# A change to a kernel

A Trainium2 kernel in raw Bass. Each change is traced through the code before it is run; then its result is given, and at the end why.

## The inputs

From the reference program:

~~~python
D_MODEL = 2048
BATCH = 1
SEQ = 512
DEPTH = 1
DEC_BATCH = 8
DEC_SEQ = 8
PAST_LEN = 512
PAGE_SIZE = 128
N_ATT_HEADS = 8
ATT_HEAD_DIM = 128
ATT_WIDTH = N_ATT_HEADS * ATT_HEAD_DIM
N_IDX_HEADS = 16
IDX_DIM = 64
TOPK_MAX = 256
N_SSM_HEADS = 16
SSM_HEAD_DIM = 64
SSM_WIDTH = N_SSM_HEADS * SSM_HEAD_DIM
N_SSM_GROUPS = 2
SSM_STATE = 128
CONV_W = 4
CONV_DIM = SSM_WIDTH + 2 * N_SSM_GROUPS * SSM_STATE
SSD_CHUNK = 128
MIX_WIDTH = ATT_WIDTH + SSM_WIDTH
IN_WIDTH = 3 * ATT_WIDTH + N_IDX_HEADS * IDX_DIM + IDX_DIM + N_IDX_HEADS + SSM_WIDTH + CONV_DIM + N_SSM_HEADS
FFN_HIDDEN = -(-8 * D_MODEL // (3 * 256)) * 256
N_BUCKETS = 32
MAX_DISTANCE = 128
NORM_EPS = 1e-6
PROMPT_QBLOCK = 64
SAMPLE_QBLOCK = 1
kernel_name = "hymba_dsa_ssd_decoder_step"
~~~

The reference program's inputs, by name, type and shape:

~~~text
x_prompt: float32 [1, 512, 2048]
x_sample: float32 [8, 8, 2048]
cache_k: float32 [1, 40, 128, 8, 128]
cache_v: float32 [1, 40, 128, 8, 128]
cache_kidx: float32 [1, 40, 128, 64]
state_conv: float32 [1, 8, 3, 1536]
state_ssm: float32 [1, 8, 16, 64, 128]
page_table: int32 [8, 4]
rel_bias: float32 [32, 8]
norm_attn: float32 [1, 2048]
w_in: float32 [1, 2048, 6752]
idx_k_norm: float32 [1, 64]
conv_w: float32 [1, 4, 1536]
conv_b: float32 [1, 1536]
dt_bias: float32 [1, 16]
a_log: float32 [1, 16]
d_skip: float32 [1, 16]
ssm_norm: float32 [1, 1024]
w_out: float32 [1, 2048, 2048]
norm_ffn: float32 [1, 2048]
w_gate: float32 [1, 2048, 5632]
w_up: float32 [1, 2048, 5632]
w_down: float32 [1, 5632, 2048]
norm_final: float32 [2048]
~~~

## The kernel

This version passes the check below. Parts that the changes do not touch are left out, as marked.

~~~python
import math
import numpy as np
import concourse.bass as bass
from concourse import mybir
from contextlib import ExitStack
F32 = mybir.dt.float32
F32R = mybir.dt.float32r
I32 = mybir.dt.int32
ALU = mybir.AluOpType
ACT = mybir.ActivationFunctionType
AX = mybir.AxisListType
P = 128
DM = 2048
KT = DM // P
NP, NB, NQ = 512, 8, 8
NS = NB * NQ
# ... lines 17 to 20 left out
NM, DS = 16, 64
# ... lines 22 to 24 left out
NG = HID // 512
# ... lines 26 to 32 left out
def build(nc, I, O):
    ctx = ExitStack()
    with ctx:
# ... lines 36 to 57 left out
        eps = sb("eps", [P, 1])
# ... lines 59 to 68 left out
        xin = sb("xin", [P, 5, DM], at=spot["XR"][1])
# ... lines 70 to 187 left out
        gfin = sb("gfin", [P, DM], at=spot["hraw1"][1])
        sqy = sb("sqy", [P, 2, 512], at=spot["gs2"][0])
        ssy = sb("ssy", [P, 5, 4], at=spot["sqy"][1])
        rfin = sb("rfin", [P, 12], at=spot["ssy"][1])
        y_out = sb("y_out", [P, 4, DM], at=high)
        y_outs = sb("y_outs", [NS, DM], at=spot["y_out"][1])
        assert spot["rfin"][1] <= spot["gs2"][1]
# ... lines 195 to 210 left out
        names = """p_hi p_lo p_raw p_done e_cp e_add p_silu p_mul h_st x_g x_n x_hi x_lo gf_in y_sq ssy_sum rt_done ya_scaled ry_done y_norm m_hi mix_lo sqf_done ssf_used gate_sc silu_sc hh_done hl_done d_tile
            rfin_done y_scaled y_out bdx_out h_init h_in bias_in qpad_done lg_done nmax expd prob kout
# ... lines 213 to 309 left out
        def given(eng, name):
            b, n = use[name]
            eng.wait_ge(free[b], n + 1)
# ... lines 313 to 321 left out
        G0, NL = 8, NG - 8
        TL, CL = TF + 16 * (NL - 1), CD + 8 * (NL - 1)
# ... lines 324 to 326 left out
        POS = {v: c for c, v in enumerate(seq)}
        ADD = {v: n + 1 for n, v in enumerate(v for v in seq if v[1] in (1, 4, 5, 6))}
        KEEP = {v: n + 1 for n, v in enumerate(v for v in seq if v[1] in (0, 2, 3))}
# ... lines 330 to 343 left out
        def y_tok(t):
            return y_out[:, t, :] if t < 4 else y_outs[:, :]
        @block.sync
        def _(sp):
# ... lines 348 to 404 left out
            given(sp, "bd")
# ... lines 406 to 411 left out
            for p in range(4, 15):
                if p == 6:
                    sp.wait_ge(s["tile_taken"], 9)
                    given(sp, ("sct", 2))
# ... lines 416 to 430 left out
            for g in range(3):
                given(sp, ("tail", g))
# ... lines 433 to 475 left out
            def load_mix(n, lo, hi):
                sp.dma_start(mx[:, lo:hi, :], mixS[lo:hi].rearrange("k p n -> p k n")).then_inc(mx_in[n], 16)
# ... lines 478 to 591 left out
            def down_rows(g, half):
                return lambda dst: [(dst.rearrange("p (k c) -> p k c", c=1024), bass.AP(I["w_down"].tensor, g * (4 * P * DM) + 1024 * half, [[DM, P], [P * DM, 4], [1, 1024]]))]
# ... lines 594 to 639 left out
            for e, q in enumerate(FIRST):
# ... lines 641 to 649 left out
                for j in range(7):
                    load_operand(e, j)
                if e == 0:
                    store_hidden(NPAIR // 2 - 1)
                    load_sums(q)
                    load_weights(q + 1)
                    sp.wait_ge(s["h_st"], 16 * (NPAIR // 2))
                    load_sums(q + 1)
                else:
                    load_weights(q + 1)
                    store_sums(q - 1)
                    next_sums(q - 1)
                for r in range(q + 2, q + 8):
                    load_weights(r)
                    store_sums(r - 2)
                    next_sums(r - 2)
            load_hidden(G0, 0)
            slot_free(NALL - 2)
            to_slot(0, down_rows(G0, 0))
            store_sums(NALL - 2)
            sp.wait_ge(s["p_done"], NPROD - 3)
            for t in range(3):
                for n in range(2):
                    sp.wait_ge(xr_st[n], 16 * (4 + t + 1) + 128)
                sp.dma_start(XD[:, 4 * t:4 * t + 4, :], xrS[4 * t:4 * t + 4].rearrange("k p n -> p k n")).then_inc(xd_in[t], 16)
            sp.wait_ge(xr_st[0], 16 * 16)
            sp.dma_start(XD[:, 12:14, :], xrS[12:14].rearrange("k p n -> p k n")).then_inc(xd_in[3], 16)
            slot_free(NALL - 1)
            to_slot(1, down_rows(G0, 1))
            sp.wait_ge(s["p_done"], NPROD)
            load_hidden(G0 + 1, 1)
            store_sums(NALL - 1)
            sp.wait_ge(xr_st[1], 16 * 16)
            sp.dma_start(XD[:, 14:16, :], xrS[14:16].rearrange("k p n -> p k n")).then_inc(xd_in[3], 16)
            sp.dma_start(gfin[:, :], I["norm_final"].partition_broadcast(P)).then_inc(s["gf_in"], 16)
            sp.wait_ge(s["w_lo"], CD + 4)
            to_slot(0, down_rows(G0 + 1, 0))
            sp.wait_ge(s["w_lo"], CD + 8)
            to_slot(1, down_rows(G0 + 1, 1))
            for g in range(2, NL):
                sp.wait_ge(s["hl_done"], 4 * g - 4)
                load_hidden(G0 + g, g % 2)
                for d in range(2):
# ... lines 693 to 700 stand in the diff
        def upper(act, c, raw, half, w=P):
            if not (isinstance(c, int) and c < 2):
                act.wait_ge(s["w_used"], c - 1)
            nc.scalar.copy(WH[:, half, :, 0:w], raw[:, 8 * half:8 * half + 8, :]).then_inc(s["w_hi"], 1)
        def lower(pool, c, raw, half, w=P):
            pool.wait_ge(s["w_hi"], c + 1)
            nc.gpsimd.tensor_tensor(WL[:, half, :, 0:w], raw[:, 8 * half:8 * half + 8, :], WH[:, half, :, 0:w].bitcast(F32), ALU.subtract).then_inc(s["w_lo"], 1)
        def w_down_half(pslot, h):
            return WRAW[:, 2 * pslot:2 * pslot + 2, :].rearrange("p s c -> p (s c)").rearrange("p (k c) -> p k c", c=1024)[:, :, 256 * h:256 * h + 256]
        def as_down(w, half):
            return w[:, half, :, :].rearrange("p (k t) c -> p k (t c)", t=2)
        def upper_p(act, c, h, f, down, slot=None):
            if slot == 3:
                nc.scalar.copy(W3[:, 0, :, :], raw_pair((1, 0)[f % 2], h // 2)[:, 8 * (h % 2):8 * (h % 2) + 8, :]).then_inc(s["w_hi"], 1)
                return
            act.wait_ge(s["w_used"], c - 1)
            if slot is not None:
                nc.scalar.copy(WH[:, slot, :, :], raw_pair((1, 0)[f % 2], h // 2)[:, 8 * (h % 2):8 * (h % 2) + 8, :]).then_inc(s["w_hi"], 1)
            elif down:
                nc.scalar.copy(as_down(WH, h % 2), w_down_half((1, 0)[f % 2], h)).then_inc(s["w_hi"], 1)
            else:
                nc.scalar.copy(WH[:, h % 2, :, :], raw_pair((1, 0)[f % 2], h // 2)[:, 8 * (h % 2):8 * (h % 2) + 8, :]).then_inc(s["w_hi"], 1)
        def lower_p(pool, c, h, f, down, slot=None):
            pool.wait_ge(s["w_hi"], c + 1)
            if slot == 3:
                nc.gpsimd.tensor_tensor(W3[:, 1, :, :], raw_pair((1, 0)[f % 2], h // 2)[:, 8 * (h % 2):8 * (h % 2) + 8, :], W3[:, 0, :, :].bitcast(F32), ALU.subtract).then_inc(s["w_lo"], 1)
            elif slot is not None:
                nc.gpsimd.tensor_tensor(WL[:, slot, :, :], raw_pair((1, 0)[f % 2], h // 2)[:, 8 * (h % 2):8 * (h % 2) + 8, :], WH[:, slot, :, :].bitcast(F32), ALU.subtract).then_inc(s["w_lo"], 1)
            elif down:
                nc.gpsimd.tensor_tensor(as_down(WL, h % 2), w_down_half((1, 0)[f % 2], h), as_down(WH, h % 2).bitcast(F32), ALU.subtract).then_inc(s["w_lo"], 1)
            else:
                nc.gpsimd.tensor_tensor(WL[:, h % 2, :, :], raw_pair((1, 0)[f % 2], h // 2)[:, 8 * (h % 2):8 * (h % 2) + 8, :], WH[:, h % 2, :, :].bitcast(F32), ALU.subtract).then_inc(s["w_lo"], 1)
        def upper8(act, c, raw, half):
            act.wait_ge(s["w_used"], c - 1)
            nc.scalar.copy(WH[:, half, :, :], raw).then_inc(s["w_hi"], 1)
        def lower8(pool, c, raw, half):
            pool.wait_ge(s["w_hi"], c + 1)
            nc.gpsimd.tensor_tensor(WL[:, half, :, :], raw, WH[:, half, :, :].bitcast(F32), ALU.subtract).then_inc(s["w_lo"], 1)
        raw_side = WRAW[:, 0, 0:KT * 112].rearrange("p (k c) -> p k c", c=112)
        def raw_pair(pslot, j):
            return WRAW[:, 2 * pslot:2 * pslot + 2, :].rearrange("p s (k c) -> p (s k c)", c=P).rearrange("p (k c) -> p k c", c=256)[:, :, j * P:(j + 1) * P]
        def w_high(r):
            return W3[:, 0, :, :] if r == 1 else WH[:, r // 2, :, :]
# ... lines 744 to 757 left out
        def _(pool):
# ... lines 759 to 776 left out
            with pool.Fori(0, NL) as g:
# ... lines 778 to 795 left out
        def _(pe):
# ... lines 797 to 867 left out
            def prompt_scores(hp, t):
                if hp == 0 and t == 1:
                    given(pe, "ki0")
                    given(pe, "ki1")
# ... lines 872 to 885 left out
            def cached_scores(p):
                if p == 0:
                    pe.wait_ge(s["qis_done"], 4)
                given(pe, ("kcT", p))
# ... lines 890 to 894 left out
            def combine(b):
# ... lines 896 to 898 left out
                given(pe, ("ss", b))
# ... lines 900 to 1213 left out
                        for wt, m in ((WH, 0), (WH, 1), (WL, 0)):
                            for h in range(2):
                                last = mm(G[(slot + t) % 2][:, h, 0:HALF], wt[:, half, 2 * k + t, :], hid[:, m, k, h * HALF:(h + 1) * HALF],
                                          start=(k == 0 and wt is WH and m == 0), stop=(k == 3 and wt is WL))
                    last.then_inc(s["w_used"] if t else s["d_tile"], 1)
            def seventh(c, q, j, r, up):
                out = F[up][:, BANK[j], 0:HALF]
                wh, wl, act = w_high(r), w_low(r), xo[OPERANDS[j]]
                pe.wait_ge(s["p_lo"], c + 1)
                if j == 0 and q >= 2:
                    pe.wait_ge(s["e_add"], ADD[q - 2, 6])
                if j in (2, 4, 5):
                    pe.wait_ge(s["e_cp"], KEEP[q, {2: 0, 4: 2, 5: 3}[j]])
                if j == 6:
                    pe.wait_ge(s["e_add"], ADD[q, 4])
                for k in range(8):
                    for wt, m in ((wh, 0), (wh, 1), (wl, 0)):
                        last = mm(out, wt[:, k, :], act[:, m, k, :], start=(j in (0, 1, 3) and k == 0 and wt is wh and m == 0), stop=(k == 7 and wt is wl), skip_group_check=True)
                last.then_inc(s["p_done"], 1)
            for c, (q, j) in enumerate(seq):
                if c == 0:
                    pe.wait_ge(s["tile_taken"], T3 + KT)
                if c < 7:
                    pe.wait_ge(s["x_lo"], c + 1)
                if c == 4:
                    norm_sum()
                if q in FIRST:
                    pe.wait_ge(s["x_lo"], 7 * FIRST.index(q) + 7 + j + 1)
                seventh(c, q, j, c % 3, q % 2)
            def group_pe(g, b, after=None):
                pe.wait_ge(s["hl_done"], 4 * g + 4)
                for h in range(8):
                    down_half(8 * g + (CD + h), h % 2, 16 * g + (TF + 2 * h), 2 * h, H[b])
                    if after:
                        after(h)
            group_pe(0, 0)
            group_pe(NL - 2, 1)
            def back(m):
                pe.wait_ge(s["tile_taken"], TL + 4 * m + 4)
                for t in range(5):
                    name = ("y", m, t)
                    rows = P if t < 4 else NS
                    claim(pe, name)
# ... lines 1257 to 1263 stand in the diff
            copy, actv = nc.scalar.copy, nc.scalar.activation
            act.dma_start(ident[:, :], I["ident"]).then_inc(s["id_in"], 16)
            act.dma_start(WRAW[:, 0, 0:KT * 112], I["w_side"]).then_inc(w_in[0], 32)
            act.dma_start(g_attn[:, :], I["norm_attn"]).then_inc(s["g_in"], 16)
            def token_squares(t):
                rows = P if t < 4 else NS
                act.wait_ge(x_in[t], 16)
                if t:
                    act.wait_ge(s["ssx_done"], t)
                actv(WRAW[0:rows, 1, :], xin[0:rows, t, :], ACT.Square, accum_out=ssx[0:rows, t:t + 1]).then_inc(s["ssx_done"], 1)
            for n in range(0, 20, 2):
                t, c = n // 4, n % 4
                rows = P if t < 4 else NS
                wait(act, ("x", n))
                ins = copy(XR[:, 4 * c:4 * c + 4, t * P:t * P + rows], bank(("x", n))[:, 0:4 * rows].rearrange("p (a b) -> p a b", a=4))
                taken(ins, ("x", n))
                if n == 10:
                    act.wait_ge(w_in[0], 32)
                    for h in range(2):
                        upper(act, h, raw_side, h, 112)
            act.wait_ge(s["g_in"], 16)
            for k in range(KT):
                if k % 4 == 0:
                    act.wait_ge(free[k // 4], 5)
                actv(AH[:, k, :], XR[:, k, :], ACT.Copy, scale=g_attn[:, k:k + 1]).then_inc(s["a_hi"], 1)
            def hi(c):
                p, j, h = (c + 2) // 4, (c - 2) % 4 // 2, c % 2
                if (c - 2) % 4 == 0:
                    act.wait_ge(w_in[p % 2], 16 * (p // 2 + 2) if p % 2 == 0 else 16 * (p // 2 + 1))
                upper(act, c, raw_pair(p % 2, j), h)
            token_squares(0)
            hi(2)
            for t in range(1, 4):
                token_squares(t)
            hi(3)
            token_squares(4)
            act.wait_ge(s["init"], 3)
            act.wait_ge(s["ssx_done"], 5)
            actv(ssx[:, 5:9], ssx[:, 0:4], ACT.Sqrt, bias=eps[:, :], scale=1.0 / DM).then_inc(s["ssx_rt"], 1)
            actv(ssx[0:NS, 9:10], ssx[0:NS, 4:5], ACT.Sqrt, bias=eps[0:NS, :], scale=1.0 / DM).then_inc(s["ssx_rt"], 1)
            hi(4)
            flat = rstd[:, :, :].rearrange("p a b -> p (a b)")
            wait(act, "ss0")
# ... lines 1307 to 1309 left out
            for c in range(5, 8):
                hi(c)
# ... lines 1312 to 1325 left out
            actv(small[:, 8:13], small[:, 0:5], ACT.Sqrt, bias=eps[:, :], scale=1.0 / DI).then_inc(s["ki_rt"], 1)
            act.wait_ge(s["c_in"], 16 * NCONST)
            actv(dvec[:, 2:3], dvec[:, 1:2], ACT.Exp).then_inc(s["dt_a"], 1)
            hi(8)
            act.wait_ge(s["dt_b"], 1)
            actv(dtmp[:, 2, :], dtmp[:, 1, :], ACT.Exp).then_inc(s["dt_a"], 1)
            act.wait_ge(s["dt_b"], 2)
            actv(dtmp[:, 3, :], dtmp[:, 3, :], ACT.Ln).then_inc(s["dt_a"], 1)
            hi(9)
            act.wait_ge(s["dt_b"], 3)
            actv(da[:, 2, :], da[:, 2, :], ACT.Exp).then_inc(s["dt_a"], 1)
            hi(10)
            hi(11)
# ... lines 1339 to 1347 left out
            for c in range(12, 19):
                hi(c)
            n = 0
            act.wait_ge(s["da_st"], 1)
            for z in range(8):
                hi(19 + 2 * z)
                for t in (1, 2, 3):
                    for e in range(2):
# ... lines 1356 to 1359 left out
                        ins = actv(rl[:, n % 2, 0:(t + 1) * P], bank(name)[:, 0:(t + 1) * P], ACT.Relu)
                        taken(ins, name)
                        n += 1
                hi(20 + 2 * z)
                if z % 2 == 0:
# ... lines 1365 to 1369 left out
                    for b in (z, z + 1):
# ... lines 1371 to 1373 left out
                        ins = actv(rl[:, 2 + b % 2, :], bank(("ss", b))[:, :], ACT.Relu)
                        taken(ins, ("ss", b))
                act.wait_ge(s["tile_taken"], z + 10)
                actv(ev[:, z % 2, :, :], ev[:, z % 2, :, :], ACT.Silu).then_inc(s["ev_silu"], 1)
                act.wait_ge(s["ev_silu"], z + 1)
                act.dma_start(zS[z], ev[:, z % 2, :, :].rearrange("p a b -> p (a b)")).then_inc(ev_st[z % 2], 16)
            for g in range(2):
                wait(act, f"new{g}")
                act.wait_ge(s["rl_used"], n + g - 1)
                ins = actv(rl[0:NS, g, :], bank(f"new{g}")[0:NS, :], ACT.Relu)
# ... lines 1384 to 1387 left out
            def first_tap(m):
# ... lines 1389 to 1393 left out
                actv(flat[:, 0:NP], cb[:, j, 0:NP], ACT.Identity, scale=convw[:, m, 0:1], bias=convw[:, m, 4:5])
                actv(flat[:, NP:NT].rearrange("p (b t) -> p b t", b=NB), cs[:, j, :, 0:NQ], ACT.Identity, scale=convw[:, m, 0:1], bias=convw[:, m, 4:5]).then_inc(s["tap0"], 1)
            def conv_silu(m):
                act.wait_ge(s["cv_done"], m + 1)
                actv(ev[:, m % 2, :, :], ev[:, m % 2, :, :], ACT.Silu).then_inc(s["cv_silu"], 1)
                act.wait_ge(s["cv_silu"], m + 1)
                act.dma_start(xcS[m], ev[:, m % 2, :, :].rearrange("p a b -> p (a b)")).then_inc(ev_st[m % 2], 16)
            for m in range(-1, 12):
                if m < 11:
                    hi(37 + 2 * m)
                if m < 10:
                    hi(38 + 2 * m)
# ... lines 1406 to 1421 left out
            for g in range(2):
                given(act, ("tail", g))
# ... lines 1424 to 1433 left out
            def exp_logits(i, t):
# ... lines 1435 to 1437 left out
                actv(v, v, ACT.Exp, bias=stat[:, 0, t:t + 1], accum_out=stat[:, 1, t:t + 1]).then_inc(s["expd"], 1)
            def exp_decay(i, n):
                act.wait_ge(s["seg"], 10 * i + (n - 9))
                rows = P if n < 8 else NS
                actv(ex[0:rows, n % 2, 0:rows], ex[0:rows, n % 2, 0:rows], ACT.Exp).then_inc(s["exd"], 1)
# ... lines 1443 to 1469 left out
            def turn_act(i, att=True, units=True, mamba=True, nxt=True):
# ... lines 1471 to 1484 left out
                actv(ea[:, :], ea[:, :], ACT.Exp).then_inc(s["ea_done"], 1)
                for e in range(2):
                    ins = actv(elt[:, e, :].rearrange("p (c j) -> p c j", j=1), abc[:, e, 0:NP].rearrange("p (c j) -> p c j", j=P)[:, :, P - 1:P], ACT.Exp)
# ... lines 1488 to 1539 left out
                    act.wait_ge(s["vout"], 32 * a)
                    act.wait_ge(s["mixa"], 16 * a)
                evac_tokens(i, "vtok", vtok)
                def probs(t):
                    if t >= 2:
                        twait(act, f"pv{t - 2}", i)
                    evac(i, f"pt{t}", pt[:, t % 2, 0:(t + 1) * P], bank(f"pt{t}")[:, 0:(t + 1) * P])
                def outputs(t):
                    evac(i, f"pv{t}", attT[:, t * P:(t + 1) * P], bank(f"pv{t}")[:, 0:P])
                probs(0)
                exp_logits(i, 4)
                if not units:
                    actv(stat[:, 2, 7:8], eps[:, 0:1], ACT.Sqrt)
                probs(1)
                outputs(0)
                probs(2)
                outputs(1)
                store_tokens(a, "vtok", vtok, s["vout"], None, "v")
                probs(3)
                twait(act, "pts", i)
                ttaken(copy(kcaT[:, 0, :], bank("pts")[:, :]), "pts")
                twait(act, "fin", i)
                copy(ptn[:, :], bank("fin")[0:NS, P:2 * P])
                if later:
                    act.wait_ge(s["finout"], 16 * a)
                evac(i, "fin", fin, bank("fin")[:, 0:P])
                outputs(2)
                if not units:
                    act.wait_ge(s["ssy_done"], 1)
                    for h in range(2):
                        actv(rstd[:, h, :], G[(T3 + 1) % 2][:, h, 0:HALF], ACT.Sqrt, bias=eps[:, :], scale=1.0 / (NM * DS)).then_inc(s["ssy_taken"], 1)
                    hi_p(C3 + 1, 2, 0, 1)
                outputs(3)
                tgiven(act, "fin", i)
                act.dma_start(bass.AP(O["ssm_prompt"].tensor, a * (P * P), [[P, P], [1, P]]), fin).then_inc(s["finout"], 16)
                act.wait_ge(s["y_done"], i)
                act.dma_start(bass.AP(mixS.tensor, a * (P * NT) + 8 * P * NT, [[NT, P], [1, NT]]), xs[:, :]).then_inc(s["ymix"], 16)
                evac(i, "ats", attT[:, NP:NT].rearrange("p (m c q) -> p m c q", m=2, c=4),
                     bank("ats")[:, 0:P].rearrange("p (c m q) -> p m c q", c=4, m=4)[:, 0:2, :, :])
                tgiven(act, "ats", i)
                act.dma_start(bass.AP(mixS.tensor, a * (P * NT), [[NT, P], [1, NT]]), attT[:, :]).then_inc(s["mixa"], 16)
            turn_act(0, att=False, mamba=False)
            turn_act(1)
            for i in range(2, 7):
# ... lines 1584 to 1591 stand in the diff
                        act.wait_ge(s["y_sq"], n - 1)
                    actv(sqy[0:rows, n % 2, :], bank(("y", m, t))[0:rows, :], ACT.Square, accum_out=ssy[0:rows, t, m:m + 1]).then_inc(s["y_sq"], 1)
            mix_high(7)
            act.wait_ge(s["lg_done"], 5 * 7 + 5)
            hi_p(C3 + 2, ATT_FIRST[2], 0, 3)
            mix_high(8)
            hi_p(C3 + 3, ATT_FIRST[3], 0, 1)
            for j in range(9, KT):
                mix_high(j)
            def squares(n):
                act.wait_ge(s["tile_taken"], T3 + n + 1)
                if n >= 2:
                    act.wait_ge(s["ssf_used"], n - 1)
                actv(sqf[:, n % 2, :], xt[:, n % 2, :], ACT.Square).then_inc(s["sqf_done"], 1)
                act.dma_start(xrS[n], xt[:, n % 2, :]).then_inc(xr_st[n % 2], 16)
            def weigh_x(n):
                act.wait_ge(s["tile_taken"], T3 + n + 1)
                actv(XR[:, n, :], xt[:, n % 2, :], ACT.Copy, scale=gains[:, n:n + 1]).then_inc(s["x_g"], 1)
            def x_high(name, src):
                copy(xo[name][:, 0, :, :], src).then_inc(s["x_hi"], 1)
            def cast(c, q, j, r, up):
                if c in (0, 2):
                    act.wait_ge(s["w_used"], C3 + 31 + c // 2)
                elif c > 2:
                    act.wait_ge(s["p_done"], c - 2)
                if j == 0:
                    act.wait_ge(w_ld[up], 16 * (q - up) + 160)
                if j >= 2 and j < 6:
                    act.wait_ge(s["p_raw"], RAW[q, ("second", "sum", "difference", "fourth")[j - 2]])
                copy(w_high(r), operand(up, j, r)).then_inc(s["p_hi"], 1)
            def keep(q, j, up):
                n = {0: 0, 2: 1, 3: 2}[j]
                act.wait_ge(s["p_done"], POS[q, j] + 1)
                if q:
                    act.wait_ge(s["e_add"], ADD[q - 1, (1, 5, 4)[n]])
                copy(kept[:, n, :], F[up][:, BANK[j], 0:HALF]).then_inc(s["e_cp"], 1)
            def gates(p):
                for t in range(2):
                    act.wait_ge(s["gate_sc"], 2 * p + t + 1)
                    actv(gs2[:, t, :], gs2[:, t, :], ACT.Silu).then_inc(s["p_silu"], 1)
            def window(c):
                q1, j1 = seq[c - 1]
                if j1 in (0, 2, 3):
                    keep(q1, j1, q1 % 2)
# ... lines 1636 to 1670 left out
            x_high("t4", x_part(1, 0))
            cast(6, 0, 6, 0, 0)
            for h in range(2):
                wait(act, f"ssf{h}")
                taken(actv(rstd[:, h, :], bank(f"ssf{h}")[:, 0:HALF], ACT.Sqrt, bias=eps[:, :], scale=1.0 / DM), f"ssf{h}")
            def turn_high(e, n):
                j = n + 4
                if 0 <= j < 7:
                    act.wait_ge(op_in[j], 16 * e + OP_BASE[j] + 16)
                    copy(xo[OPERANDS[j]][:, 0, :, :], x_raw[OPERANDS[j]][:, :, :]).then_inc(s["x_hi"], 1)
            for c in range(5, NPROD):
                window(c)
                if c % 14 == 9 and c // 14 < NPAIR // 2:
                    gates(c // 14)
                for e, q in enumerate(FIRST):
                    turn_high(e, c - 7 * q)
            def upper_d(g, h):
                c, f = 8 * g + (CD + h), h // 4
                if h % 4 == 0:
                    act.wait_ge(w_ld[f], 32 * g + (128 + 16 * NALL + 32))
                if isinstance(g, int) and g == 0 and h < 2:
                    act.wait_ge(s["p_done"], NPROD - 2 + 2 * h)
                upper_p(act, c, h % 4, f, True)
            def high_hidden(g, b, j):
                if j == 0:
                    act.wait_ge(hr_in[b], 8 * (g - b) + 16)
                    if isinstance(g, int) and g < 2:
                        act.wait_ge(s["p_done"], NPROD - 5 if g == 0 else NPROD)
                    else:
                        act.wait_ge(s["w_used"], 8 * g + (CD - 8))
                copy(H[b][:, 0, j, :], hraw[b][:, j, :]).then_inc(s["hh_done"], 1)
            def group_act(g, b, more=True, after=None):
                for h in range(8):
                    upper_d(g, h)
                    if more and 2 <= h < 6:
                        high_hidden(g + 1, 1 - b, h - 2)
                    if after:
                        after(h)
            for j in range(4):
                high_hidden(0, 0, j)
            group_act(0, 0)
            group_act(NL - 2, 1)
            def finish_sums(h):
# ... lines 1714 to 1731 stand in the diff
            chained = [0]
            def link(ins):
                chained[0] += 1
                ins.then_inc(s["chain"], 1)
                dve.wait_ge(s["chain"], chained[0])
            nc.vector.memset(ones[:, :], 1.0).then_inc(s["init"], 1)
            nc.vector.memset(eps[:, :], EPS).then_inc(s["init"], 1)
            nc.vector.memset(tokd[:, :, :, :], 0.0).then_inc(s["init"], 1)
            for n in range(1, 20, 2):
                t, c = n // 4, n % 4
                rows = P if t < 4 else NS
                wait(dve, ("x", n))
                taken(cp(XR[:, 4 * c:4 * c + 4, t * P:t * P + rows], bank(("x", n))[:, 0:4 * rows].rearrange("p (a b) -> p a b", a=4)), ("x", n))
            for k in range(KT):
                if k % 4 == 0:
                    dve.wait_ge(free[k // 4], 5)
                dve.wait_ge(s["a_hi"], k + 1)
                stt(AL[:, k, :], XR[:, k, :], g_attn[:, k:k + 1], AH[:, k, :].bitcast(F32), ALU.mult, ALU.subtract).then_inc(s["a_lo"], 1)
            dve.wait_ge(s["ssx_rt"], 2)
            nc.vector.reciprocal(ssx[:, 0:4], ssx[:, 5:9]).then_inc(s["ssx_inv"], 1)
            nc.vector.reciprocal(ssx[0:NS, 4:5], ssx[0:NS, 9:10]).then_inc(s["ssx_inv"], 1)
            dve.wait_ge(s["id_in"], 16)
            dve.wait_ge(s["ssx_inv"], 2)
            tt(diag[:, 0:4, :], ident[:, :].rearrange("p (t n) -> p t n", t=1).to_broadcast([P, 4, P]),
               ssx[:, 0:4].rearrange("p (t n) -> p t n", n=1).to_broadcast([P, 4, P]), ALU.mult).then_inc(s["diag_done"], 1)
            ts_(diag[0:NS, 4, 0:NS], ident[0:NS, 0:NS], ssx[0:NS, 4:5], None, ALU.mult).then_inc(s["diag_done"], 1)
            dve.wait_ge(s["x_store"], 16)
            nc.vector.memset(kwt[:, :, :], 0.0).then_inc(s["init"], 1)
            for h in range(2):
                given(dve, f"ss{h}")
            dve.wait_ge(s["w_used"], 2)
            ins = tt(kwd[:, :].rearrange("p (a b) -> p a b", a=2), G[0][0:112, :, 0:HALF], rstd[0:112, :, :], ALU.mult)
            ins.then_inc(s["tile_taken"], 1)
            def take_qi(h):
                dve.wait_ge(s["w_used"], 2 * h + 4)
                ins = tt(qi2[:, h, :].rearrange("p (a b) -> p a b", a=2), G[(h + 1) % 2][:, :, 0:HALF], rstd[:, :, :], ALU.mult)
                ins.then_inc(s["tile_taken"], 1)
            take_qi(0)
            given(dve, "kw0")
            given(dve, "kw1")
            link(nc.vector.memset(small[:, 0:8], 0.0))
            link(tt(kin[:, :, 0, :], kwt[:, :, 0:DI], kwt[:, :, 0:DI], ALU.mult))
            nc.vector.reduce_sum(small[:, 0:5], kin[:, :, 0, :], AX.X).then_inc(s["ki_ms"], 1)
            link(cp(wtok[:, :, :], kwt[:, :, 64:80]))
            dve.wait_ge(s["ki_rt"], 1)
            link(nc.vector.reciprocal(small[:, 0:5], small[:, 8:13]))
# ... lines 1778 to 1783 left out
            link(ts_(dvec[:, 3:4], dvec[:, 2:3], -1.0, None, ALU.mult))
            link(ts_(dtmp[:, 0, :], dtmp[:, 0, :], dvec[:, 0:1], None, ALU.add))
# ... lines 1786 to 1788 left out
            ts_(dtmp[:, 3, :], dtmp[:, 2, :], 1.0, None, ALU.add).then_inc(s["dt_b"], 1)
            dve.wait_ge(s["dt_b"], 2)
            link(ts_(da[:, 1, :], dtmp[:, 2, :], 1.0, None, ALU.add))
            link(nc.vector.reciprocal(da[:, 0, :], da[:, 1, :]))
# ... lines 1793 to 1797 left out
            link(ts_(dtmp[:, 0, :], da[:, 0, :], dvec[:, 3:4], None, ALU.mult))
# ... lines 1799 to 1802 left out
            for lo, hi, n in ((0, NP, P), (NP, NT, NQ)):
                v = da[:, 1, lo:hi].rearrange("p (c j) -> p c j", j=n)
                last = tt(da[:, 2, lo:hi].rearrange("p (c j) -> p c j", j=n), v[:, :, n - 1:n].to_broadcast([NM, (hi - lo) // n, n]), v, ALU.subtract)
# ... lines 1806 to 1826 left out
            given(dve, ("tok", 1))
            given(dve, ("tok", 2))
# ... lines 1829 to 1832 left out
            for z in range(8):
                for t in (1, 2, 3):
                    for e in range(2):
# ... lines 1836 to 1838 left out
                        given(dve, ("score", z, t, e))
# ... lines 1840 to 1843 left out
                        else:
                            ts_(dst, src, wtok[:, t, h:h + 1], None, ALU.mult).then_inc(s["rl_used"], 1)
# ... lines 1846 to 1855 left out
            for g in range(2):
                given(dve, f"new{g}")
# ... lines 1858 to 1898 left out
            def pick_largest(r, lo, hi, finish=False):
# ... lines 1900 to 1906 left out
                for i in range(lo, hi):
# ... lines 1908 to 1910 left out
                if finish:
# ... lines 1912 to 1914 left out
                    link(ts_(g_, src, thr, None, ALU.is_gt, ALU.add, accum_out=cnt))
                    link(ts_(need, cnt, -1.0, float(k), ALU.mult, ALU.add))
                    link(ts_(e_, src, thr, None, ALU.is_equal))
# ... lines 1918 to 1920 left out
                    ts_(dst, g_, 1.0, BIG, ALU.subtract, ALU.mult).then_inc(s["topk"], 1)
                    dve.wait_ge(s["topk"], r + 1)
            given(dve, ("sct", 2))
# ... lines 1924 to 1928 left out
            for m in range(12):
                take_xbc(m)
                if m == 3:
# ... lines 1932 to 1934 left out
                    given(dve, "nperm")
# ... lines 1936 to 1945 left out
            for m in range(3):
                given(dve, ("tail", m))
# ... lines 1948 to 1963 left out
            def logits(i, t):
# ... lines 1965 to 1974 left out
                nc.vector.reduce_max(stat[:, 0, t:t + 1], v, AX.X, negate=True).then_inc(s["nmax"], 1)
            def normal(i, t):
# ... lines 1977 to 1979 left out
                la(nc.vector.reciprocal(stat[:, 2, t:t + 1], stat[:, 1, t:t + 1]))
                ts_(v, v, stat[:, 2, t:t + 1], None, ALU.mult).then_inc(s["prob"], 1)
            def seg(i, n):
                c, e = n // 2, n % 2
                rows = P if c < 4 else NS
                ts_(ex[0:rows, e, 0:rows], abc[0:rows, e, c * P:c * P + rows], colb[0:rows, c, 1, e:e + 1], 0.0, ALU.subtract, ALU.min).then_inc(s["seg"], 1)
# ... lines 1986 to 1993 left out
            def take_y(i, c):
                name = f"y{c}" if c < 4 else "ys"
                lo, hi = (c * P, (c + 1) * P) if c < 4 else (NP, NT)
                twait(dve, name, i)
                if c:
                    tt(ea[:, lo:hi], ea[:, lo:hi], bank(name)[:, P:P + hi - lo], ALU.mult)
                ttaken(stt(xs[:, lo:hi], xs[:, lo:hi], dcol[:, :], bank(name)[:, 0:hi - lo], ALU.mult, ALU.add), name)
# ... lines 2001 to 2003 left out
            def turn_dve(i, att=True, units=True, mamba=True):
# ... lines 2005 to 2054 left out
                for c in range(1, 4):
                    for e in range(2):
                        lo, hi = e * DS, (e + 1) * DS
                        ins = stt(hT[:, c, lo:hi], hT[:, c - 1, lo:hi], elt[:, e, c:c + 1], bank("su")[:, c * P + lo:c * P + hi], ALU.mult, ALU.add)
# ... lines 2059 to 2077 left out
                nc.vector.reduce_max(stat[:, 0, 4:5], lgs[:, :], AX.X, negate=True).then_inc(s["nmax"], 1)
# ... lines 2079 to 2102 left out
                if not units:
                    dve.wait_ge(s["ssy_taken"], 2)
                    nc.vector.reciprocal(rstd[:, 0, :], rstd[:, 0, :])
                twait(dve, "pvs", i)
                la(ts_(attS[:, :], bank("pvs")[:, 0:P], hmask[:, 0:1], None, ALU.mult))
# ... lines 2108 to 2111 left out
                if not units:
                    nc.vector.reciprocal(rstd[:, 1, :], rstd[:, 1, :]).then_inc(s["ry_done"], 1)
# ... lines 2114 to 2272 left out
            for c in range(5, NPROD):
                q1, j1 = seq[c - 1]
                if c + 2 < NPROD:
                    q2, j2 = seq[c + 2]
                    prepare(c + 2, q2, j2, (c + 2) % 3, q2 % 2, lambda: gather(q1, j1, q1 % 2))
                    if j2 == 5 and q2 % 2 == 0 and 0 < q2 <= 32:
                        sums(q2 // 2 - 1)
                    if c in (6, 7):
                        given(dve, f"ssf{c - 6}")
                        nc.vector.reciprocal(rstd[:, c - 6, :], rstd[:, c - 6, :]).then_inc(s["ry_done"], 1)
                    if q2 % 2 and q2 < NPAIR and j2 in (3, 4, 5):
                        for t in ((0,), (1,), (0, 1))[j2 - 3]:
                            scale_gate(q2 // 2, t, j2 == 5)
                else:
                    if c == NPROD - 1:
                        for j in range(4):
                            low_hidden(0, 0, j)
                    gather(q1, j1, q1 % 2)
                for e, q in enumerate(FIRST):
                    turn_low(e, c - 7 * q)
            gather(NALL - 1, 6, 1)
            dve.wait_ge(xr_st[0], 16 * 16)
            nc.vector.memset(ssy[:, :, :], 1.0)
            nc.vector.memset(rfin[:, :], 1.0).then_inc(s["rt_done"], 1)
            def take_down(g, n):
                if n % 2:
                    dve.wait_ge(s["w_used"], 8 * g + (CD + n // 2 + 1))
                else:
                    dve.wait_ge(s["d_tile"], 8 * g + (n // 2 + 1))
                if isinstance(g, int) and g == 0 and n % 4 == 0:
                    dve.wait_ge(xd_in[n // 4], 32 if n == 12 else 16)
                tt(two(XD[:, n, :]), G[n % 2][:, :, 0:HALF], two(XD[:, n, :]), ALU.add).then_inc(s["tile_taken"], 1)
            def group_dve(g, b, more=True, after=None):
                for n in range(KT):
                    take_down(g, n)
                    if more and 6 <= n < 10:
                        low_hidden(g + 1, 1 - b, n - 6)
                    if after:
                        after(n)
            def take_back(m, t):
                name = ("y", m, t)
                rows = P if t < 4 else NS
                dve.wait_ge(s["y_sq"], 5 * m + t + 1)
                taken(tt(y_tok(t)[:, 512 * m:512 * m + 512], bank(name)[0:rows, :], gfin[0:rows, 512 * m:512 * m + 512], ALU.mult), name)
            group_dve(0, 0)
            group_dve(NL - 2, 1)
# ... lines 2319 to 2340 stand in the diff
        return rel
    return min(16 + int(math.log(rel / 16) / math.log(8) * 16), 31)
def kernel(**inputs):
    import concourse.bacc as _bacc
    from concourse.bass_utils import run_bass_kernel_spmd as _run
    f = np.float32
    nc = _bacc.Bacc("TRN2", target_bir_lowering=False, num_devices=1)
    a = dict(inputs)
    arrays = {"x_prompt": a["x_prompt"][0], "x_sample": a["x_sample"].reshape(NS, DM), "w_in": a["w_in"][0],
              "w_side": np.concatenate([a["w_in"][0][:, KI0:KI0 + 96], a["w_in"][0][:, DT0:DT0 + 16]], axis=1).reshape(KT, P, 112).transpose(1, 0, 2).reshape(P, KT * 112),
              "conv": np.concatenate([a["conv_w"][0].reshape(4, 12, P), a["conv_b"][0].reshape(1, 12, P)]).transpose(2, 1, 0),
              "norm_attn": a["norm_attn"][0].reshape(KT, P).T, "idx_k_norm": a["idx_k_norm"][0],
              "cache_kidx": a["cache_kidx"][0].reshape(-1, DI), "state_conv": a["state_conv"][0].reshape(24, CONV),
              "page_table": a["page_table"].reshape(-1), "rel_bias": a["rel_bias"],
              "dt_bias": a["dt_bias"][0], "a_log": a["a_log"][0], "d_skip": a["d_skip"][0], "ssm_norm": a["ssm_norm"][0].reshape(8, P).T, "norm_ffn": a["norm_ffn"][0].reshape(KT, P).T, "norm_final": a["norm_final"],
              "w_out": a["w_out"][0], "w_gate": a["w_gate"][0], "w_up": a["w_up"][0], "w_down": a["w_down"][0],
              "cache_k": a["cache_k"][0].reshape(-1, QKV), "cache_v": a["cache_v"][0].reshape(-1, QKV), "state_ssm": a["state_ssm"][0].reshape(-1, P)}
    onehot = np.zeros((32, REL), f)
    for j in range(REL):
        onehot[bucket(255 - j), j] += 1
        onehot[31, j] -= 1
    row = np.arange(P)
    tok = np.arange(NS)
    later = row[None, :] > row[:, None]
    place = 32 * (tok // NQ % 4) + NQ * (tok // (4 * NQ)) + tok % NQ
    sel = np.zeros((P, NB, P), f)
    for b in range(NB):
        sel[row, b, place[b * NQ + row % NQ]] = 1
    decode_mask = np.zeros((P, NS), f)
    row_half = np.zeros((P, 2), f)
    row_half[place, tok // (4 * NQ)] = 1
    same = (tok[:, None] // NQ == tok[None, :] // NQ)
    decode_mask[place] = np.where(same & (tok[None, :] <= tok[:, None]), f(0), f(MASKED))
    arrays |= {"ident": np.eye(P, dtype=f), "onehot": onehot, "select_row": sel,
               "causal_score": np.where(later, f(MASKED), f(0)).astype(f), "causal_logit": np.where(later, f(-BIG), f(0)).astype(f),
               "causal_T": np.triu(np.ones((P, P), f)), "decode_T": (same & (tok[None, :] >= tok[:, None])).astype(f),
               "own_sequence": (tok[:, None] // NQ == np.arange(NB)[None, :]).astype(f),
               "decode_mask": decode_mask, "row_half": row_half, "row_of_token": (place[:, None] == row[None, :]).astype(f)}
    arrays = {f"in_{k}": np.ascontiguousarray(v) for k, v in arrays.items()}
    I = {k[3:]: nc.dram_tensor(k, v.shape, mybir.dt.from_np(v.dtype), kind="ExternalInput").ap() for k, v in arrays.items()}
    outs = {"y_prompt": (NP, DM), "y_sample": (NS, DM), "kidx_prompt": (NP, DI), "kidx_sample": (NS, DI), "conv_prompt": (3, CONV), "conv_sample": (24, CONV),
            "k_prompt": (NP, QKV), "v_prompt": (NP, QKV), "k_sample": (NS, QKV), "v_sample": (NS, QKV),
            "ssm_prompt": (NM * DS, P), "ssm_sample": (NB * NM * DS, P)}
    O = {k: nc.dram_tensor(k, v, F32, kind="ExternalOutput").ap() for k, v in outs.items()}
    build(nc, I, O)
    r = _run(nc, [arrays], core_ids=[0]).results[0]
    shapes = (("y_prompt", (1, NP, DM)), ("y_sample", (NB, NQ, DM)), ("k_prompt", (1, 1, NP, NH, DH)), ("v_prompt", (1, 1, NP, NH, DH)),
# ... lines 2388 to 2391 left out
~~~

## The check

Each version is built for the chip and then run in the instruction-level simulator with its race detector on. The run must end, and the outputs must be finite and agree with the reference within bounds. A version can fail by a data race, a semaphore race, a deadlock, NaN or inf, wrong values, a read of memory that it has not written, or a refusal by the build. The simulator fills memory that was never written with NaN and refuses most reads of bytes that still belong to an earlier tile. The race detector takes semaphore waits and drains, with what follows from them, as order. Queue order serves between TensorE's matmuls and transposes, except in the row-tile case below; on another engine it does not order a compute instruction's write after an earlier compute instruction's read, whatever the distance. It also counts as data races, when nothing orders them, two engines on one PSUM bank and 32-partition quadrant, reads included; two matmuls from different row tiles of one tiling mode into one bank and quadrant; and two Pool instructions in which different Q7 cores both read or both write the same 16 partitions, the cores being counted from each operand's start partition. A wait on an engine's compute instruction covers its earlier compute instructions. Most reads of SBUF or PSUM bytes last written under another tensor's name are refused, padding included.

## Change 1, to the kernel above

~~~diff
--- before.py
+++ after.py
@@ -693,8 +693,8 @@
                     sp.wait_ge(s["w_lo"], CD + 8 * g + 4 * d - 4)
                     to_slot(d, down_rows(G0 + g, d))
             sp.wait_ge(s["tail_out"], 32)
-            for n, t in enumerate((0, 2, 1, 3, 4)):
-                sp.wait_ge(s["ya_scaled" if t in (2, 3) else "y_scaled"], (1, 2, 1, 2, 3)[t])
+            for n, t in enumerate((0, 1, 2, 4, 3)):
+                sp.wait_ge(s["ya_scaled" if t in (1, 3) else "y_scaled"], (1, 1, 2, 2, 3)[t])
                 src = y_tok(t)
                 sp.dma_start(O["y_prompt"][t * P:(t + 1) * P, :] if t < 4 else O["y_sample"], src).then_inc(s["y_out"], 16)
             sp.wait_ge(s["y_out"], 80)
@@ -1257,7 +1257,7 @@
                     for j in range(4):
                         last = tr(bank(name)[0:rows, j * P:(j + 1) * P], XD[:, 4 * m + j, t * P:t * P + rows], ident[:, :])
                     made(last, name)
-            group_pe(NL - 1, 0, lambda h: back((h - 3) // 2) if h in (3, 5, 7) else None)
+            group_pe(NL - 1, 0, lambda h: back((h - 2) // 2) if h in (2, 4, 6) else None)
             back(3)
         @block.scalar
         def _(act):
@@ -1584,8 +1584,8 @@
                 turn_act(i)
             turn_act(7, nxt=False)
             turn_act(8, units=False)
-            def token_sums(m):
-                for t in range(5):
+            def token_sums(m, ts=range(5)):
+                for t in ts:
                     n, rows = 5 * m + t, P if t < 4 else NS
                     wait(act, ("y", m, t))
                     if n >= 2:
@@ -1714,18 +1714,22 @@
                 if h == 1:
                     act.wait_ge(s["rt_done"], 1)
                     actv(rfin[:, 10:11], rfin[:, 11:12], ACT.Sqrt, bias=eps[:, :]).then_inc(s["rt_done"], 1)
-                if h in (5, 7):
-                    token_sums((h - 5) // 2)
-            group_act(NL - 1, 0, False, finish_sums)
-            token_sums(2)
-            token_sums(3)
-            act.wait_ge(s["ssy_sum"], 1)
-            actv(rfin[:, 5:10], rfin[:, 0:5], ACT.Sqrt, bias=eps[:, :], scale=1.0 / DM).then_inc(s["rt_done"], 1)
-            act.wait_ge(s["rfin_done"], 1)
-            for t in (2, 3):
+                if h in (4, 6):
+                    token_sums((h - 4) // 2)
+            def scale_rows(t):
+                act.wait_ge(s["rfin_done"], 1 if t < 2 else 2)
                 for m in range(4):
                     given(act, ("y", m, t))
                 actv(y_tok(t), y_tok(t), ACT.Copy, scale=rfin[:, t:t + 1]).then_inc(s["ya_scaled"], 1)
+            group_act(NL - 1, 0, False, finish_sums)
+            token_sums(2)
+            for n, (ts, lo, hi) in enumerate((((0, 1, 2), 0, 2), ((3, 4), 2, 5))):
+                token_sums(3, ts)
+                if n:
+                    scale_rows(1)
+                act.wait_ge(s["ssy_sum"], n + 1)
+                actv(rfin[:, 5 + lo:5 + hi], rfin[:, lo:hi], ACT.Sqrt, bias=eps[:, :], scale=1.0 / DM).then_inc(s["rt_done"], 1)
+            scale_rows(3)
         @block.vector
         def _(dve):
             ts_, tt, stt, cp = nc.vector.tensor_scalar, nc.vector.tensor_tensor, nc.vector.scalar_tensor_tensor, nc.vector.tensor_copy
@@ -2319,22 +2323,31 @@
             def finish_rows(n):
                 if n == 7:
                     dve.wait_ge(s["gf_in"], 16)
-                if n in (7, 11, 15):
+                if n in (6, 10, 14):
                     for t in range(5):
                         take_back(n // 4 - 1, t)
+            def row_sums(lo, hi):
+                dve.wait_ge(s["y_sq"], 15 + hi)
+                nc.vector.reduce_sum(rfin[:, lo:hi], ssy[:, lo:hi, :], AX.X).then_inc(s["ssy_sum"], 1)
+            def row_scales(n, lo, hi, own_ts):
+                dve.wait_ge(s["rt_done"], n + 3)
+                nc.vector.reciprocal(rfin[:, lo:hi], rfin[:, 5 + lo:5 + hi]).then_inc(s["rfin_done"], 1)
+                dve.wait_ge(s["rfin_done"], n + 1)
+                for t in own_ts:
+                    rows = P if t < 4 else NS
+                    for m in range(4):
+                        given(dve, ("y", m, t))
+                    ts_(y_tok(t), y_tok(t), rfin[0:rows, t:t + 1], None, ALU.mult).then_inc(s["y_scaled"], 1)
             group_dve(NL - 1, 0, False, finish_rows)
-            for t in range(5):
-                take_back(3, t)
-            dve.wait_ge(s["y_sq"], 20)
-            nc.vector.reduce_sum(rfin[:, 0:5], ssy[:, :, :], AX.X).then_inc(s["ssy_sum"], 1)
-            dve.wait_ge(s["rt_done"], 3)
-            nc.vector.reciprocal(rfin[:, 0:5], rfin[:, 5:10]).then_inc(s["rfin_done"], 1)
-            dve.wait_ge(s["rfin_done"], 1)
-            for t in (0, 1, 4):
-                rows = P if t < 4 else NS
-                for m in range(4):
-                    given(dve, ("y", m, t))
-                ts_(y_tok(t), y_tok(t), rfin[0:rows, t:t + 1], None, ALU.mult).then_inc(s["y_scaled"], 1)
+            take_back(3, 0)
+            take_back(3, 1)
+            row_sums(0, 2)
+            take_back(3, 2)
+            row_scales(0, 0, 2, (0,))
+            take_back(3, 3)
+            take_back(3, 4)
+            row_sums(2, 5)
+            row_scales(1, 2, 5, (2, 4))
 def bucket(rel):
     rel = max(rel, 0)
     if rel < 16:
~~~

### Trace

1. The diff, hunk by hunk.
 - sync: final stores run t = 0, 1, 2, 4, 3, waiting on `ya_scaled` for t in (1, 3) and on `y_scaled` otherwise, values (1,1,2,2,3)[t].
 - PE: `back(0..2)` is called after halves h = 2, 4, 6 of the last down group, not after 3, 5, 7. It fills PSUM banks ("y", m, t).
 - ACT: `token_sums` takes a list of tokens. Buffers are `sqy` and `ssy`, semaphore `y_sq`.
 - ACT: sums move to h = 4, 6. `scale_rows` is new. The final Sqrt is split over `rfin` columns 5:7 and 7:10. Semaphores are `ssy_sum`, `rt_done`, `rfin_done`, `ya_scaled`.
 - DVE: `take_back` moves to n = 6, 10, 14. `row_sums` and `row_scales` split the reduction, reciprocal and scaling.

2. Store counts. DVE scales t = 0, then 2, 4, so `y_scaled` is 1, 2, 3. ACT scales t = 1, then 3, so `ya_scaled` is 1, 2. Sync waits 1 for t=0, ya 1 for t=1, 2 for t=2, 3 for t=4 and ya 2 for t=3. Each wait covers the tile stored, and five stores give 80. These agree.

3. Sqrt handshake. `rt_done` receives 1 from the DVE memset, 2 from ACT at h = 1, then 3 and 4 from the two Sqrts. `row_scales(0,...)` waits n+3 = 3 and `row_scales(1,...)` waits 4. `ssy_sum` reaches 1 after columns 0:2 and 2 after 2:5, and ACT waits n+1. `scale_rows(1)` waits `rfin_done` 1, while `scale_rows(3)` waits 2. All of these match.

4. Are the squares complete before each reduction? `y_sq` counts 5*m + t + 1. For m = 3, t = 1 it is 17 = 15 + 2, and the last is 20 = 15 + 5. `dve.wait_ge(s["y_sq"], 15 + hi)` covers both. The first reciprocal writes `rfin` 0:2, which the first Sqrt read earlier; the wait on `rt_done` 3 orders that. The second works on separate columns.

5. Now the moved `back` calls. In the last group, `down_half` h produces tiles 2h and 2h+1. Its first tile increments `d_tile`, its second `w_used` (`last.then_inc(s["w_used"] if t else s["d_tile"], 1)`). After h = 2, PE has issued tiles 0..5 only. `back(0)` waits `tile_taken` >= TL + 4, so DVE must have taken tiles 0..3. Those come from halves 0 and 1, so this wait is met.

6. How many banks can the y tiles use? The down tiles are `G[(slot + t) % 2][:, h, 0:HALF]` with two tiles of two halves. DVE writes a 2-by-HALF result over NT = 576 columns, so HALF is 288. Two halves are 2304 bytes, more than one 2 KiB bank, and one matmul output must lie in one bank. G therefore occupies four banks. The Trainium skill (PSUM) gives eight banks per partition. A y tile of `4*P` fp32 columns fills a whole bank. While halves of the last group are still to come, G keeps its four, so at most four banks remain for y. The x transposes, five uses each over `free[0..3]`, fit the same split. The table itself is in left-out lines, but the count does not need it.

7. `back(0)` loops t = 0..4 with `claim(pe, name)` before each, so five tiles go through at most four banks. Some tile among them must reuse the bank of an earlier y(0, t'), with four in rotation y(0,4) after y(0,0). The body of `claim` is left out; its partner `given` waits on `free[b]`, the count that `taken` raises. For y, `taken` stands only in `take_back`, on DVE. If `claim` did not wait, PE would overwrite a bank still being read, so it must wait for `take_back(0, 0)` or another of them.

8. When does DVE reach `take_back(0, 0)`? `finish_rows(n)` is the `after` call, run after `take_down(g, n)`, and now acts at n = 6. `take_down(g, 6)` is even, so it waits `d_tile` >= 8g + (6//2 + 1) = 8g + 4. That fourth increment of the group belongs to `down_half` h = 3. PE issues it only after `after(2)`, that is after `back(0)` returns.

9. Could the old placement have had the same cycle? Before, `back(0)` followed h = 3, with tiles 0..7 issued. DVE acted at n = 7, whose wait is `w_used` >= 8g + CD + 4, met by h = 3. All needed tiles preceded `back(0)` on PE. Now DVE moved one tile (7 to 6) while PE moved one half (two tiles, 7 to 5). Tile 6 falls on the wrong side.

10. Does ACT open the cycle? At h = 4, `upper_d` waits `w_used` >= c - 1 = 8g + CD + 3, met by halves 0..2. `token_sums(0)` squares y(0,0) and the other tiles made, then waits at the tile PE cannot claim. It raises `y_sq` but never `free`. `lower` work on Pool for half 3 supplies weights only. Nothing outside DVE releases the bank.

11. A middle case confirms the pattern: `back(1)` after h = 4 has tiles to 9, while DVE takes m = 1 after n = 10, which needs half 5. `back(2)` after h = 6 has tiles to 13, and DVE needs tile 14. The same cycle stands at each. `back(3)` follows all halves and would be fine.

12. New operands: `rfin[:, lo:hi]` and `ssy[:, lo:hi, :]` are SBUF fp32 and were set to 1.0 by memsets. In `scale_rows`, `y_tok(t)` for t = 1, 3 is written by `take_back` and guarded by `given`. No fault is seen there.

13. Weighing: the tail arithmetic is sound. The early `back(0)` makes PE wait for a y bank that DVE frees only after tile 6, whose matmuls stand behind that wait on PE. This holds on every schedule, before any output is finished. The forecast is a deadlock in the last down group; the remaining doubt is the left-out bank table and `claim`.

Verdict before the run: it deadlocks (chance of passing: 5 in 100).

### Result

The version deadlocked.

~~~text
DeadlockException: Deadlock detected!
simulate(): machine quiescent with 21 timeline(s) still parked — deadlock:
  core 0 I-24075: parked on SemWait { wait: SyncWait { sync_type: semaphore, id: 251, ant_name: Some("free0"), wait_mode: sem_ge_imm, wait_value: Some(147), wait_reg: None }, receive_overhead_ns: 29 }
  core 0 I-28178: parked on SemWait { wait: SyncWait { sync_type: semaphore, id: 247, ant_name: Some("full0"), wait_mode: sem_ge_imm, wait_value: Some(148), wait_reg: None }, receive_overhead_ns: 4 }
  core 0 I-33492: parked on SemWait { wait: SyncWait { sync_type: semaphore, id: 128, ant_name: Some("d_tile"), wait_mode: sem_ge_imm, wait_value: Some(20), wait_reg: None }, receive_overhead_ns: 7 }
[cut]
~~~

## Trying a fix

Steps 7 and 8: PE likely waits at "free0" 147, ACT at "full0" 148, DVE at "d_tile" 20 = 8*2 + 4 (message cut). Take-backs after n = 5, 9, 13 keep PE's earlier `back`. The `gf_in` wait at n = 7 now follows `gfin`'s first read; move it too.

~~~diff
--- before.py
+++ after.py
@@ -2322,7 +2322,7 @@
             group_dve(NL - 2, 1)
             def finish_rows(n):
-                if n == 7:
+                if n == 5:
                     dve.wait_ge(s["gf_in"], 16)
-                if n in (6, 10, 14):
+                if n in (5, 9, 13):
                     for t in range(5):
                         take_back(n // 4 - 1, t)
~~~

Tiles 5, 9 and 13 are the last ones of halves 2, 4 and 6, which PE issues before each early `back`, and `n // 4 - 1` still gives 0, 1, 2. ACT's sums follow `upper_d` 4 and 6, which need only halves 0..2 and 0..4. The `gf_in` wait again precedes the first read. The remaining risk is the left-out address table: `y_out` is written two tiles earlier than in the original. A pass is likely. Chance of passing: 88 in 100.

The patched version passed the check.

The pass confirms that takes after n = 5, 9 and 13 clear the cycle; the patched version was not run on a chip. The patch cures it and gives up no part of the change, though DVE now takes tile 6 after five y tiles. The forecast's "need only halves 0..2" is too narrow: `upper_d` 4 also waits on `w_ld[f]`. The moved `gf_in` wait was not tested alone, so its need is not proven by the run.

## Why change 1 failed

The rule comes from the code: a wait cannot be met when its increment stands behind a wait that depends on it. Before the change, the last tile that DVE needed before each early `take_back` belonged to a half that PE issued before the matching `back`.

The second point has its own rule: a wait for a load, or another wait from which its completion follows, has to stand before the first read of the loaded bytes. DVE's wait on `gf_in` orders the load of `gfin`, so it moves with the first `take_back`.

A chip would hang as well: these are real semaphore waits, and the Trainium skill (Debugging Trainium Hangs) lists an unsatisfiable set of waits as a cause.

The trace in hindsight. The forecast of a deadlock was right, and step 8 decided it. Step 13 says too much with "before any output is finished": `turn_act` issues the `ssm_prompt` stores earlier, and only the y outputs are sure to be unfinished.

The trace missed that `take_back` at n = 6 reads `gfin` before DVE waits on `gf_in` at n = 7; the deadlock came first, so the run did not show it. Step 7 rested on the left-out body of `claim`, and the rotation it names on the left-out bank table, which the count of step 6 does not need; the parked wait on `free0` supports a wait in `claim`, though the message does not name its engine or tile.

The cycles that step 11 gives for `back(1)` and `back(2)` were not reached in the run. The tail arithmetic of steps 2 to 4 stands unchanged in the patched version, which passed the check.

To carry over. When a block that reuses PSUM banks is moved earlier between matmul groups, list the tiles issued before it on PE and check that the engine freeing its banks needs no later tile first. Check the wait before each free by number, since moving the two sides by different amounts can close a cycle. Where the first read of loaded bytes moves ahead of the wait for their load, move that wait too.
